# A change to a kernel

A Trainium2 kernel in Tile. Each change is traced through the code before it is run; then its result is given, and at the end why.

## The inputs

From the reference program:

~~~python
D_MODEL = 1024
BATCH = 1
SEQ = 1024
DEPTH = 2
N_MIXERS = 2
SSD_D_INNER = 2 * D_MODEL
SSD_HEAD_DIM = 64
SSD_N_HEADS = SSD_D_INNER // SSD_HEAD_DIM
SSD_N_GROUPS = 4
SSD_HEADS_PER_GROUP = SSD_N_HEADS // SSD_N_GROUPS
SSD_D_STATE = 128
SSD_D_CONV = 4
SSD_CHUNK = 128
SSD_CONV_DIM = SSD_D_INNER + 2 * SSD_N_GROUPS * SSD_D_STATE
SSD_D_IN_PROJ = SSD_D_INNER + SSD_CONV_DIM + SSD_N_HEADS
ATT_HEAD_DIM = 64
ATT_HEADS_PER_GROUP = 8
ATT_PATTERNS = ((128, 1), (512, 4), (2048, 16))
ATT_N_GROUPS = len(ATT_PATTERNS)
ATT_QKV_DIM = ATT_N_GROUPS * 3 * ATT_HEADS_PER_GROUP * ATT_HEAD_DIM
ATT_OUT_DIM = ATT_HEADS_PER_GROUP * ATT_HEAD_DIM
ROPE_THETA = 500000.0
ROPE_DIM = ATT_HEAD_DIM // 4
MOE_N_GROUPS = 4
MOE_EXPERTS_PER_GROUP = 8
MOE_N_EXPERTS = MOE_N_GROUPS * MOE_EXPERTS_PER_GROUP
MOE_TOP_K = 2
MOE_HIDDEN = 512
MOE_BLOCK = 128
DEEPNORM_ALPHA = (2 * DEPTH) ** 0.25
DEEPNORM_BETA = (8 * DEPTH) ** -0.25
LN_EPS = 1e-5
RMS_EPS = 1e-5
NEG_INF = -1e30
~~~

The reference program's inputs, by name, type and shape:

~~~text
x: float32 [1, 1024, 1024]
positions: int32 [1, 1024]
ssd_w_in: float32 [1, 1024, 5152]
ssd_conv_w: float32 [1, 4, 3072]
ssd_conv_b: float32 [1, 3072]
ssd_dt_bias: float32 [1, 32]
ssd_a_log: float32 [1, 32]
ssd_d: float32 [1, 32]
ssd_norm_w: float32 [1, 2048]
ssd_w_out: float32 [1, 2048, 1024]
attn_w_qkv: float32 [1, 1024, 4608]
attn_w_o: float32 [1, 512, 1024]
ln_g: float32 [2, 2, 1024]
ln_b: float32 [2, 2, 1024]
moe_w_router_group: float32 [2, 1024, 4]
moe_b_router_group: float32 [2, 4]
moe_w_router_expert: float32 [2, 1024, 32]
moe_b_router_expert: float32 [2, 32]
moe_w_gate: float32 [2, 32, 1024, 512]
moe_w_up: float32 [2, 32, 1024, 512]
moe_w_down: float32 [2, 32, 512, 1024]
~~~

## The kernel

This version passes the check below. Parts that the changes do not touch are left out, as marked.

~~~python
import math
from contextlib import ExitStack
import numpy as np
import concourse.bass as bass
import concourse.tile as tile
from concourse import mybir
from concourse.masks import make_identity
from concourse._compat import with_exitstack
F32 = mybir.dt.float32
F32R = mybir.dt.float32r
I32 = mybir.dt.int32
BF = mybir.dt.bfloat16
# ... lines 13 to 15 left out
PSUM = bass.MemoryType.PSUM
DRAM = bass.MemoryType.DRAM
P = 128
D = 1024
T = 1024
NT = T // P
KD = D // P
NH = 32
INNER = 2048
CONVD = 3072
ALPHA = 4.0 ** 0.25
EPS = 1e-5
LAG = 1
# ... lines 29 to 34 stand in the diff
    t0, step = run
    return dap(ap, t0 * per * width + base, [[step * per * width, P], [1, width]])
class Pools:
    def __init__(self, rest, **names):
        self.rest, self.names = rest, names
    def tile(self, shape, dtype, name, **kw):
        return self.names.get(name, self.rest).tile(shape, dtype, name=name, **kw)
class Threads:
# ... lines 43 to 47 left out
    def run(self):
        while self.live:
            best = None
            for it in self.live:
                if it[2] is not None and not it[2]():
# ... lines 53 to 57 left out
                if best is None or it[1] < best[1]:
                    best = it
            assert best is not None, "every thread waits"
# ... lines 61 to 71 left out
class Common:
    def __init__(self, nc, pool):
# ... lines 74 to 80 left out
        nc.gpsimd.affine_select(out=self.striu_b, in_=self.ones_b, compare_op=ALU.is_gt, fill=0.0, base=0,
                                pattern=[[1, P]], channel_multiplier=-1)
        self.down = pool.tile([P, 12], F32, name="down")
        nc.gpsimd.iota(self.down[:, 0:4], pattern=[[-1, 4]], base=4, channel_multiplier=0,
                       allow_small_or_imprecise_dtypes=True)
        nc.gpsimd.iota(self.down[:, 4:12], pattern=[[-1, 8]], base=8, channel_multiplier=0,
# ... lines 87 to 89 left out
        self.iotap = pool.tile([P, P], F32, name="iotap")
        nc.gpsimd.iota(self.iotap, pattern=[[1, P]], base=0, channel_multiplier=0,
                       allow_small_or_imprecise_dtypes=True)
        self.iota = self.iotap[:, 0:32]
        self.triu = pool.tile([P, P], F32, name="triu")
        nc.gpsimd.affine_select(out=self.triu, in_=self.ones, compare_op=ALU.is_ge, fill=0.0, base=0,
                                pattern=[[1, P]], channel_multiplier=-1)
def split(nc, hi, lo, src):
    nc.scalar.activation(hi, src, AF.Copy)
    nc.vector.tensor_sub(lo, src, hi.bitcast(F32))
def mm3(nc, out, sh, sl, mh, ml, first, last):
    nc.tensor.matmul(out, lhsT=sh, rhs=mh, start=first, stop=False)
    nc.tensor.matmul(out, lhsT=sh, rhs=ml, start=False, stop=False)
    nc.tensor.matmul(out, lhsT=sl, rhs=mh, start=False, stop=last)
def layer_norm(nc, cm, pool, dst, src, g, b, last=False):
    st = pool.tile([P, 2, 6], F32, name="ln_st", bufs=2)
    for i in range(2):
        nc.vector.bn_stats(st[:, i, :], src[:, i * 512:(i + 1) * 512])
# ... lines 108 to 111 left out
    if last:
        nc.vector.scalar_tensor_tensor(src, src, mv[:, 0:1], g, op0=ALU.subtract, op1=ALU.mult)
        nc.vector.scalar_tensor_tensor(dst, src, mv[:, 3:4], b, op0=ALU.mult, op1=ALU.add)
        return
    nc.vector.scalar_tensor_tensor(mv[:, 2:3], mv[:, 0:1], -1.0, mv[:, 3:4], op0=ALU.mult, op1=ALU.mult)
    nc.scalar.activation(src, src, AF.Identity, scale=mv[:, 3:4], bias=mv[:, 2:3])
    nc.vector.tensor_mul(src, src, g)
    nc.gpsimd.tensor_tensor(dst, src, b, op=ALU.add)
def ssd_phase(tc, cm, x, w_in, conv_w, conv_b, dt_bias, a_log, d_skip, norm_w, w_out, ln_g, ln_b, router):
# ... lines 121 to 125 left out
    with ctx:
        cp = ctx.enter_context(tc.tile_pool(name="a_const", bufs=1, reuse_waits="tile"))
        lp = ctx.enter_context(tc.tile_pool(name="a_late", bufs=2, reuse_waits="tile"))
        ep = ctx.enter_context(tc.tile_pool(name="a_early", bufs=2, reuse_waits="tile"))
        sp = ctx.enter_context(tc.tile_pool(name="a_scan", bufs=2, reuse_waits="tile"))
        sp = Pools(sp, **{n: lp for n in "acc yh yl rs rstd ln_st ln_mv".split()},
                   **{n: ep for n in "BT CT xs zs cv_t cv_v".split()})
        wp = Pools(ep, xth=lp, xtl=lp)
        dr = ctx.enter_context(tc.tile_pool(name="a_dram", bufs=1, space=DRAM))
        ps = ctx.enter_context(tc.tile_pool(name="a_ps", bufs=1, reuse_waits="tile", space=PSUM))
        def pmm(shape, name="mm", bufs=3):
            return ps.tile(shape, F32, name=name, bufs=bufs)
        cw = cp.tile([P, P], F32, name="cw")
        rows = sp.tile([P, P], F32, name="cv_t", bufs=2)
        nc.gpsimd.memset(rows, 0.0)
        nc.sync.dma_start(rows[0:96], conv_w.rearrange("j (t p) -> (j t) p", p=P))
        nc.sync.dma_start(rows[96:120], conv_b.rearrange("(t p) -> t p", p=P))
        pt = pmm([P, 512], "tr", 1)
        nc.tensor.transpose(pt[:, :P], rows, cm.ident)
        nc.scalar.activation(cw, pt[:, :P], AF.Copy, scale=0.5)
# ... lines 146 to 148 left out
        pt = pmm([P, 512], "tr", 1)
        nc.tensor.transpose(pt[:, :16], rows2, cm.ident[:16, :16])
        nc.scalar.activation(nwt, pt[:, :16], AF.Copy)
# ... lines 152 to 162 left out
        lng = cp.tile([P, D], F32, name="lng")
        nc.gpsimd.dma_start(lng, dap(ln_g, 0, [[0, P], [1, D]]))
        lnb = cp.tile([P, D], F32, name="lnb")
        nc.gpsimd.dma_start(lnb, dap(ln_b, 0, [[0, P], [1, D]]))
        wdr = sp.tile([P, KD, NH], F32, name="cv_v", bufs=2)
        nc.sync.dma_start(wdr, w_in[:, 5120:5152].rearrange("(k p) n -> p k n", p=P))
        wdh = cp.tile([P, KD, NH], F32R, name="wdh")
        wdl = cp.tile([P, KD, NH], F32R, name="wdl")
# ... lines 171 to 174 left out
        def prep(h):
            xh = wp.tile([P, KD, 512], F32R, name="xth", bufs=1)
            xl = wp.tile([P, KD, 512], F32R, name="xtl", bufs=1)
            st["x", h] = (xh, xl)
            for c in range(4):
                xt = sp.tile([P, D], F32, name="E", bufs=2)
                nc.sync.dma_start(xt, x[(4 * h + c) * P:(4 * h + c + 1) * P, :])
                for q in range(2):
                    pt = pmm([P, 4, P], "tr", 1)
                    for k in range(4):
                        nc.tensor.transpose(pt[:, k, :], xt[:, (4 * q + k) * P:(4 * q + k + 1) * P], cm.ident)
                    split(nc, xh[:, 4 * q:4 * q + 4, c * P:(c + 1) * P],
                          xl[:, 4 * q:4 * q + 4, c * P:(c + 1) * P], pt)
                    yield 500, 0
        def times(h):
            xh, xl = st["x", h]
            N4 = [P, 4, NH]
            pd = pmm([NH, 512], "sm", 1)
            for k in range(KD):
                mm3(nc, pd, wdh[:, k, :], wdl[:, k, :], xh[:, k, :], xl[:, k, :], k == 0, k == KD - 1)
# ... lines 195 to 200 left out
            def small(name, **kw):
# ... lines 202 to 241 left out
        def load(src):
            wr = wp.tile([P, src.shape[0] // P, src.shape[1]], F32, name="wr", bufs=3)
            nc.sync.dma_start(wr, src.rearrange("(k p) n -> p k n", p=P))
            return wr
        def wsplit(wr):
            wh = wp.tile(list(wr.shape), F32R, name="wh", bufs=2)
            wl = wp.tile(list(wr.shape), F32R, name="wl", bufs=2)
            split(nc, wh, wl, wr)
            return wh, wl
        def scaled(g, ns):
            wr = load(w_out[512 * g:512 * g + 512, ns])
# ... lines 253 to 256 left out
        def ftile(h, w):
            xh, xl = st["x", h]
            wh, wl = w
# ... lines 260 to 291 left out
        def out_unit(h, g, n, w):
            ns = slice(n * 256, (n + 1) * 256)
            wh, wl = w
# ... lines 295 to 305 left out
        def stream():
# ... lines 307 to 321 left out
            def raw(i):
                if i >= len(gemms):
                    return None
                u = gemms[i]
                if u[0] == "out":
                    return scaled(u[2], slice(u[3] * 256, u[3] * 256 + 256))
                c0 = 512 * u[2] + u[3] * P if u[0] == "z" else INNER + u[3] * P
                return load(w_in[:, c0:c0 + P])
            raws = {0: raw(0), 1: raw(1)}
# ... lines 331 to 367 left out
        def scan(h, g, lat):
# ... lines 369 to 379 left out
            S = {}
            def front(c):
                cc = slice(c * P, (c + 1) * P)
# ... lines 383 to 392 left out
                px = pmm([P, 4, P], "tr", 1)
# ... lines 394 to 398 left out
                nc.vector.tensor_tensor(xr, px.rearrange("p f (s q) -> p (f s) q", s=2),
                                        dt[:, c, gh, None].to_broadcast([P, 8, 64]), op=ALU.mult)
# ... lines 401 to 403 left out
                if not (h == 1 and c == 3):
                    xrd = sp.tile([P, 8, 64], F32, name="xrd", bufs=2)
                    nc.gpsimd.tensor_tensor(xrd, xr, dte[:, c, gh, None].to_broadcast([P, 8, 64]), op=ALU.mult)
                for e in range(8):
                    nc.scalar.activation(E[:, e, :], E[:, e, :], AF.Relu, scale=-1.0,
                                         bias=cs[:, c, 8 * g + e:8 * g + e + 1])
                nc.scalar.activation(E, E, AF.Exp, scale=-1.0)
                nc.vector.tensor_tensor(E, E, cb[:, None, :].to_broadcast([P, 8, P]), op=ALU.mult)
                S[c] = E, ecs, zc, xr, xrd
            def middle(c):
                cc = slice(c * P, (c + 1) * P)
                E, ecs, zc, xr, xrd = S[c]
                first = h == 0 and c == 0
                if xrd is not None:
                    pst = pmm([P, 512], "st", 1)
                    nc.tensor.matmul(pst, lhsT=Bt[:, c, :], rhs=xrd, start=True, stop=True)
                if not first:
# ... lines 421 to 428 left out
                if first:
                    nc.vector.tensor_copy(H[g], pst)
                elif xrd is not None:
                    H3 = H[g].rearrange("p (e q) -> p e q", e=8)
                    nc.gpsimd.tensor_tensor(H3, H3, dec[:, c, gh, None].to_broadcast([P, 8, 64]), op=ALU.mult)
                    nc.vector.tensor_tensor(H[g], H[g], pst, op=ALU.add)
                y = sp.tile([P, 4, P], F32, name="y", bufs=2)
                if not first:
# ... lines 437 to 441 left out
                if not first:
# ... lines 443 to 451 left out
                S[c] = yh, yl, sq
            def back(c):
                yh, yl, sq = S.pop(c)
                pr = pmm([P, 1], "sm", 1)
                nc.tensor.matmul(pr, lhsT=sq[:, 0], rhs=onesm[:, 0:1], start=True, stop=True)
                rs = sp.tile([P, 1], F32, name="rs", bufs=2)
                nc.scalar.activation(rs, pr, AF.Copy, bias=4 * EPS)
                rstd = sp.tile([P, 1], F32, name="rstd", bufs=10)
                nc.gpsimd.tensor_tensor(rstd, rs, cm.mhalf, op=ALU.pow)
                Y.append((yh, yl, rstd))
# ... lines 462 to 471 left out
        def done(h, c):
            a = acc[h, c]
            layer_norm(nc, cm, sp, a, a, lng, lnb, h == 1)
            yield 0, 7000
            yield from st["emit"](4 * h + c, a, lambda: sp.tile([P, 4, P], F32, name="yh", bufs=5),
                                  lambda: pmm([P, 4, P], "tr", 1), lambda s: pmm(s, "sm", 1), cp)
        def last_weights():
            wh = wp.tile([P, 4, D], F32R, name="xth", bufs=1)
            wl = wp.tile([P, 4, D], F32R, name="xtl", bufs=1)
            for n in range(4):
                ns = slice(n * 256, (n + 1) * 256)
                split(nc, wh[:, :, ns], wl[:, :, ns], scaled(3, ns))
            return wh, wl
        def last(c, wh, wl):
            yield lambda: len(st["y", 1, 3]) > c and "streamed" in st
            yh, yl, rstd = st["y", 1, 3][c]
            for n in range(2):
                ns = slice(n * 512, (n + 1) * 512)
                po = pmm([P, 512])
                for k in range(4):
                    mm3(nc, po, yh[:, k, :], yl[:, k, :], wh[:, k, ns], wl[:, k, ns], k == 0, k == 3)
# ... lines 493 to 509 left out
class Router:
    def __init__(self, tc, cm, pool, keep, dram, layer, runs, w_rg, b_rg, w_re, b_re):
        nc = tc.nc
        self.tc, self.nc, self.cm, self.pool, self.runs = tc, nc, cm, pool, runs
        wr = pool.tile([P, KD, 36], F32, name=f"rw{layer}")
        nc.sync.dma_start(wr[:, :, 0:4], w_rg.rearrange("(k p) n -> p k n", p=P))
        nc.sync.dma_start(wr[:, :, 4:36], w_re.rearrange("(k p) n -> p k n", p=P))
        self.w = wr
# ... lines 518 to 521 left out
        self.lg = pool.tile([P, NT, 36], F32, name=f"lg{layer}")
        self.gates = keep.tile([P, 2, NT], F32, name=f"gates{layer}")
        self.X = dram.tile([T, D], F32, name=f"X{layer}")
        self.rid = pool.tile([P, NT, 2], F32, name=f"rid{layer}")
        for i, (t0, step) in enumerate(runs):
            nc.gpsimd.iota(self.rid[:, i, :], pattern=[[1, 2]], base=2 * t0 + 1, channel_multiplier=2 * step,
                           allow_small_or_imprecise_dtypes=True)
        self.acc = pool.tile([P, 32], F32, name=f"acc{layer}")
        self.key = pool.tile([P, 2, NT], F32, name=f"key{layer}")
        self.prefix = pool.tile([P, 9, 32], BF, name=f"prefix{layer}")
        nc.gpsimd.memset(self.prefix[:, 0, :], 0.0)
    def tile(self, i, a, half, pt, pl):
        nc = self.nc
        nc.sync.dma_start(token_rows(self.X, self.runs[i], D), a)
        hs = []
        for q in range(2):
            p = pt()
# ... lines 539 to 545 stand in the diff
            hs.append(h)
        yield 900, 1500
        lg = pl([P, 36])
        for k in range(KD):
            nc.tensor.matmul(lg, lhsT=hs[k // 4][:, k % 4, :], rhs=self.w[:, k, :], start=k == 0, stop=k == KD - 1)
        nc.vector.tensor_tensor(self.lg[:, i, :], lg, self.bias, op=ALU.add)
        yield 1700, 6000
    def group(self, i0, n, tmp, half, pp):
        nc, cm = self.nc, self.cm
        V = nc.vector
# ... lines 556 to 561 left out
        def b4(a, m):
            return a[:, :, None].to_broadcast([P, n, m])
        def first(vals, mx, down, m):
            k = t(m)
            V.tensor_tensor(k, vals, b4(mx, m), op=ALU.is_equal)
            V.tensor_tensor(k, k, down[:, None, :].to_broadcast([P, n, m]), op=ALU.mult)
            mk = t()
            V.tensor_reduce(mk, k, axis=AX.X, op=ALU.max)
            V.tensor_tensor(k, k, b4(mk, m), op=ALU.is_equal)
            return k
        gm = t()
        V.tensor_reduce(gm, gl, axis=AX.X, op=ALU.max)
        ohg = first(gl, gm, cm.down[:, 0:4], 4)
        s4 = t(4, 8)
        V.tensor_tensor(s4, el, ohg[:, :, :, None].to_broadcast([P, n, 4, 8]), op=ALU.mult)
# ... lines 577 to 579 left out
        V.tensor_reduce(m1, sel, axis=AX.X, op=ALU.max)
        oh1 = first(sel, m1, cm.down[:, 4:12], 8)
# ... lines 582 to 584 left out
        V.tensor_reduce(m2, sel2, axis=AX.X, op=ALU.max)
        oh2 = first(sel2, m2, cm.down[:, 4:12], 8)
        A = []
        for oh in (oh1, oh2):
            a = t(4, 8)
            V.tensor_tensor(a, ohg[:, :, :, None].to_broadcast([P, n, 4, 8]),
                            oh[:, :, None, :].to_broadcast([P, n, 4, 8]), op=ALU.mult)
            A.append(a.rearrange("p i g e -> p i (g e)"))
        Ab = tmp.tile([P, 4, 32], BF, name="rAb", bufs=1)[:, :n]
        V.tensor_tensor(Ab, A[0], A[1], op=ALU.add)
# ... lines 595 to 600 left out
        oc, R = [], []
        for k in range(2):
# ... lines 603 to 606 left out
            oc.append(half()[:, :n])
            V.tensor_tensor(oc[k], cm.iotap[:, None, :].to_broadcast([P, n, P]), b4(sl, P), op=ALU.is_equal)
            R.append(f)
            V.tensor_tensor(f, A[k], self.rid[:, i0:i0 + n, k, None].to_broadcast([P, n, 32]), op=ALU.mult)
        pi = t(32)
        V.scalar_tensor_tensor(pi, cm.iota[:, None, :].to_broadcast([P, n, 32]), 1024.0, pos, op0=ALU.mult, op1=ALU.add)
        yield 0, 2000
        pr = pp([P, 32])
        for k in range(2):
            for i in range(n):
                nc.tensor.matmul(pr, lhsT=oc[k][:, i, :], rhs=R[k][:, i, :], start=k + i == 0, stop=k == 1 and i == n - 1)
        if i0:
            V.tensor_tensor(self.acc, self.acc, pr, op=ALU.add)
        else:
            V.tensor_copy(self.acc, pr)
        for k in range(2):
            V.tensor_tensor(A[k], A[k], pi, op=ALU.mult)
            V.tensor_reduce(self.key[:, k, i0:i0 + n], A[k], axis=AX.X, op=ALU.add)
        ge = t(4)
        V.tensor_tensor(ge, gl, b4(gm, 4), op=ALU.subtract)
        nc.scalar.activation(ge, ge, AF.Exp)
        gw = t()
        V.tensor_reduce(gw, ge, axis=AX.X, op=ALU.add)
        V.reciprocal(gw, gw)
        ee = t(8)
        V.tensor_tensor(ee, sel, b4(m1, 8), op=ALU.subtract)
        nc.scalar.activation(ee, ee, AF.Exp)
        es = t()
        V.tensor_reduce(es, ee, axis=AX.X, op=ALU.add)
        V.reciprocal(es, es)
        V.tensor_tensor(ee, ee, b4(es, 8), op=ALU.mult)
        pw = []
        for oh in (oh1, oh2):
# ... lines 640 to 642 left out
            pw.append(w)
        sm = t()
        V.tensor_tensor(sm, pw[0], pw[1], op=ALU.add)
        V.reciprocal(sm, sm)
        V.tensor_tensor(sm, sm, gw, op=ALU.mult)
        for k in range(2):
            V.tensor_tensor(self.gates[:, k, i0:i0 + n], pw[k], sm, op=ALU.mult)
    def overflow(self, tmp, pp):
        nc, cm, V = self.nc, self.cm, self.nc.vector
# ... lines 652 to 655 left out
        V.tensor_scalar(gt, cm.iota[0:32, 1:8], 128.0, None, op0=ALU.mult)
        V.tensor_tensor(gt, gt, pc[:, 0:1].to_broadcast([32, 7]), op=ALU.is_lt)
        V.tensor_reduce(ex, gt, axis=AX.X, op=ALU.add)
        pc2 = pp([32, 2])
        nc.tensor.matmul(pc2[:, 0:1], lhsT=cm.triu[0:32, 0:32], rhs=ex, start=True, stop=True)
        M = tmp.tile([32, 33], F32, name="ov_m", bufs=1)
        V.tensor_tensor(M[:, 0:16], cm.iota[0:32, 0:16], pc2[:, 0:1].to_broadcast([32, 16]), op=ALU.is_ge)
        V.tensor_tensor(M[:, 16:32], M[:, 0:16], ex.to_broadcast([32, 16]), op=ALU.mult)
# ... lines 664 to 672 stand in the diff
        V.tensor_scalar(base, base, 128.0, None, op0=ALU.mult)
        return tab, base
    def rows(self, dst, tok, acc, tmp):
        V = self.nc.vector
        V.tensor_scalar(tmp, acc, 0.0, 2.0 * T + 1, op0=ALU.is_equal, op1=ALU.mult)
        V.scalar_tensor_tensor(dst, tmp, -1.0, acc, op0=ALU.add, op1=ALU.add)
        V.tensor_single_scalar(tok, dst, 1, op=ALU.arith_shift_right)
class Moe:
    def __init__(self, tc, cm, rt, layer, w_gate, w_up, w_down, ln_g, ln_b):
        self.tc, self.cm, self.rt, self.layer = tc, cm, rt, layer
        self.w_gate, self.w_up, self.w_down, self.ln_g, self.ln_b = w_gate, w_up, w_down, ln_g, ln_b
        self.scope = ExitStack()
    def run(self, extra=lambda tmp: None):
        tc, cm, rt = self.tc, self.cm, self.rt
        nc = tc.nc
        w_gate, w_up, w_down = self.w_gate, self.w_up, self.w_down
        self.kp = kp = self.scope.enter_context(tc.tile_pool(name=f"m_keep{self.layer}", bufs=1, reuse_waits="tile",
                                                             side="right"))
        dr = self.scope.enter_context(tc.tile_pool(name=f"m_dram{self.layer}", bufs=1, space=DRAM))
        ctx = ExitStack()
        sp = ctx.enter_context(tc.tile_pool(name="m_s", bufs=2, reuse_waits="tile"))
        hp = ctx.enter_context(tc.tile_pool(name="m_h", bufs=3, reuse_waits="tile"))
        wp = ctx.enter_context(tc.tile_pool(name="m_w", bufs=6, reuse_waits="tile"))
# ... lines 696 to 716 stand in the diff
        def gather(g, tok):
# ... lines 718 to 727 stand in the diff
            for q in range(2):
                pt = ps.tile([P, 4, P], F32, name="tr")
# ... lines 730 to 749 stand in the diff
            hh = sp.tile([P, 4, P], F32R, name="hh")
# ... lines 751 to 832 stand in the diff
TWO_PI = 2 * math.pi
def perm_rows(g, j):
    if g == 0:
        return [(0, j * P, 1, P)]
    if g == 1:
        return [(0, (j // 4) * 512 + j % 4, 4, P)]
    return [(0, 2 * j, 16, 64), (64, 2 * j + 1, 16, 64)]
class Rope:
    def __init__(self, tc, pool, tmp, positions):
        nc = tc.nc
        V = nc.vector
        pos = tmp[:, 0:24].bitcast(I32).rearrange("p (g j) -> p g j", g=3)
        nc.sync.dma_start(pos[:, 0, :], dap(positions, 0, [[1, P], [P, NT]]))
        nc.sync.dma_start(pos[:, 1, :], dap(positions, 0, [[4, P], [512, 2], [1, 4]]))
        for r in range(2):
            nc.sync.dma_start(pos[64 * r:64 * r + 64, 2, :], dap(positions, r, [[16, 64], [2, NT]]))
# ... lines 849 to 854 left out
        kk = tmp[:, 256:448].rearrange("p (a b) -> p a b", b=8)
        magic = 1.5 * 2.0 ** 23
        V.tensor_scalar(kk, ang, 1.0 / TWO_PI, magic, op0=ALU.mult, op1=ALU.add)
        V.tensor_scalar(kk, kk, magic, None, op0=ALU.subtract)
# ... lines 859 to 861 left out
        for cc in (c1, c2, c3):
            V.scalar_tensor_tensor(ang, kk, -cc, ang, op0=ALU.mult, op1=ALU.add)
# ... lines 864 to 868 left out
        V.scalar_tensor_tensor(kk, ang, -1.0, ang, op0=ALU.mult, op1=ALU.min)
        V.tensor_scalar(kk, kk, math.pi / 2, None, op0=ALU.add)
        nc.scalar.activation(self.cos, kk, AF.Sin)
        self.mask = mask = pool.tile([P, 2 * P], F32, name="mask")
        nc.gpsimd.memset(mask, 0.0)
        nc.gpsimd.affine_select(out=mask[:, 0:P], in_=mask[:, 0:P], compare_op=ALU.is_ge, fill=-1e30, base=0,
                                pattern=[[1, P]], channel_multiplier=-1)
        nc.gpsimd.affine_select(out=mask[:, P:], in_=mask[:, P:], compare_op=ALU.is_ge, fill=-1e30, base=0,
# ... lines 877 to 880 left out
def attn_phase(tc, cm, rope_, xd, before, w_qkv, w_o, ln_g, ln_b, runs, emit):
    nc = tc.nc
    w_qkv, w_o = w_qkv[0], w_o[0]
    V = nc.vector
    cosb, sinb, mask, mask2 = rope_.cos, rope_.sin, rope_.mask, rope_.mask2
    ctx = ExitStack()
    with ctx:
        wp = ctx.enter_context(tc.tile_pool(name="c_w", bufs=2, reuse_waits="tile"))
        xp = ctx.enter_context(tc.tile_pool(name="c_x", bufs=2, reuse_waits="tile"))
        dr = ctx.enter_context(tc.tile_pool(name="c_dram", bufs=1, space=DRAM))
        ps = ctx.enter_context(tc.tile_pool(name="c_ps", bufs=1, reuse_waits="tile", space=PSUM))
        sp = Pools(None, **{n: wp for n in "xt qk u1 u2 qt".split()}, **{n: xp for n in "xh xl kt".split()})
        late = {}
        def pmm(shape, name="mm", bufs=2):
            return ps.tile(shape, F32, name=name, bufs=bufs)
        def open_late():
            before.scope.close()
            cp = ctx.enter_context(tc.tile_pool(name="c_const", bufs=1, reuse_waits="tile", side="right"))
            sp.rest = ctx.enter_context(tc.tile_pool(name="c_late", bufs=2, reuse_waits="tile", side="right"))
            sp.names["mt"] = cp
            lng = cp.tile([P, D], F32, name="lng")
            nc.sync.dma_start(lng, dap(ln_g, 0, [[0, P], [1, D]]))
            lnb = cp.tile([P, D], F32, name="lnb")
            nc.sync.dma_start(lnb, dap(ln_b, 0, [[0, P], [1, D]]))
            late["ln"], late["tmp"] = (lng, lnb), cp
        od = dr.tile([2, T, 512], F32, name="od")
        mld = dr.tile([2, T, 16], F32, name="mld")
        def load(src):
            wr = wp.tile([P, src.shape[0] // P, src.shape[1]], F32, name="wr", bufs=2)
            nc.sync.dma_start(wr, src.rearrange("(k p) n -> p k n", p=P))
            return wr
        def weights(src):
            wr = load(src)
            wh = wp.tile(list(wr.shape), F32R, name="wh", bufs=2)
            wl = wp.tile(list(wr.shape), F32R, name="wl", bufs=2)
            split(nc, wh, wl, wr)
            return wh, wl
        KT, VT, QT, XS = {}, {}, {}, {}
# ... lines 919 to 921 left out
        def prep(g, j, xt=None):
            if xt is None:
                xt = sp.tile([P, D], F32, name="xt", bufs=4)
                for p0, t0, step, n in perm_rows(g, j):
                    nc.sync.dma_start(xt[p0:p0 + n, :], dap(xd, t0 * D, [[step * D, n], [1, D]]))
            xh = sp.tile([P, KD, P], F32R, name="xh", bufs=4)
            xl = sp.tile([P, KD, P], F32R, name="xl", bufs=4)
            for q in range(2):
                pt = pmm([P, 4, P], "tr", 2)
                for k in range(4):
                    nc.tensor.transpose(pt[:, k, :], xt[:, (4 * q + k) * P:(4 * q + k + 1) * P], cm.ident)
                split(nc, xh[:, 4 * q:4 * q + 4, :], xl[:, 4 * q:4 * q + 4, :], pt)
            XS[g, j] = xh, xl
        def rope(g, j, pq):
            r = sp.tile([P, 4, 64], F32, name="qk", bufs=3)
            nc.scalar.activation(r, pq.rearrange("p (a b) -> p a b", a=4), AF.Copy)
# ... lines 938 to 940 left out
            V.tensor_tensor(u1, r4, cosb[:, 8 * g + j, None, None, :].to_broadcast([P, 4, 2, 8]), op=ALU.mult)
            for z in range(2):
                V.tensor_tensor(u2[:, :, z, :], r4[:, :, 1 - z, :],
                                sinb[:, 8 * g + j, z, None, :].to_broadcast([P, 4, 8]), op=ALU.mult)
            V.tensor_tensor(r4, u1, u2, op=ALU.add)
            return r
        def flip(dst, n, r):
            pt = pmm([P, 2, P], "tr", 2)
            for i in range(2):
                nc.tensor.transpose(pt[:, i, :], r[:, 2 * i:2 * i + 2, :].rearrange("p a b -> p (a b)"), cm.ident)
            V.tensor_copy(dst[:, 2 * n:2 * n + 2, :], pt)
        def stream():
            pieces = [(i, s, n) for i in range(6) for s in (1, 0, 2) for n in range(2)]
            def piece(k):
                if k < len(pieces):
                    i, s, n = pieces[k]
                    c0 = (3 * steps[i][0] + s) * 512 + n * 256
# ... lines 958 to 968 stand in the diff
                wh, wl = nxt
                nxt = piece(k + 1)
                for c in range(4):
                    j = 4 * h + c
                    xh, xl = XS[g, j]
# ... lines 974 to 979 stand in the diff
                        nc.scalar.activation(VT[g, j][:, n * 256:(n + 1) * 256], pq, AF.Copy)
                    else:
                        dst = KT if s == 1 else QT
                        if n == 0:
                            dst[g, j] = sp.tile([P, 4, P], F32, name="kt" if s == 1 else "qt", bufs=8 if s == 1 else 5)
                        pend.append((dst[g, j], n, rope(g, j, pq)))
                    while len(pend) > (LAG if s != 2 else 0):
                        flip(*pend.pop(0))
                    if s == 2 and n == 1 and i < 5:
                        g2, h2 = steps[i + 1]
                        for cc in {1: (0,), 2: (1,), 3: (2, 3)}.get(c, ()):
                            prep(g2, 4 * h2 + cc)
# ... lines 992 to 994 left out
            for n in range(2):
                w = nxt
                nxt = piece(len(pieces) + 1) if n == 0 else None
# ... lines 998 to 1003 left out
            wo = [weights(w_o[:, n * 512:(n + 1) * 512]) for n in range(2)]
            for c in range(4, 8):
                threads.add(tail(c, wo), 0)
        def out(i, n, wh, wl):
            ns = slice(n * 512, (n + 1) * 512)
            po = pmm([P, 512])
            m = M[i]
            for k in range(4):
                mm3(nc, po, m[:, k, :], m[:, 4 + k, :], wh[:, k, :], wl[:, k, :], k == 0, k == 3)
            if n == 0:
                A[i] = sp.tile([P, D], F32, name="xt", bufs=4)
                nc.sync.dma_start(A[i], token_rows(xd, runs[i], D))
            V.scalar_tensor_tensor(A[i][:, ns], A[i][:, ns], ALPHA, po, op0=ALU.mult, op1=ALU.add)
        def finish(i):
            layer_norm(nc, cm, sp, A[i], A[i], *late["ln"], i > 3)
            yield 0, 7000
            yield from emit(i, A[i], lambda: sp.tile([P, 4, P], F32, name="s", bufs=4),
                            lambda: pmm([P, 4, P], "tr", 2), lambda s: pmm(s, "mm", 2), late["tmp"])
# ... lines 1022 to 1027 left out
        def attend(i):
# ... lines 1029 to 1036 left out
            def scores(u):
# ... lines 1038 to 1051 left out
                pS = pmm([P, 2, nk], "S", 3)
                a = slice(64 * z, 64 * z + 64)
# ... lines 1054 to 1058 left out
                for m in range(2):
                    hd = 4 * hq + 2 * m + z
                    V.tensor_tensor_reduce(out=s_[:, m, :], in0=pS[:, m, :], in1=msk, scale=1.0, scalar=-3e38,
                                           op0=ALU.add, op1=ALU.max, accum_out=ml[:, hd:hd + 1])
                    V.tensor_scalar(nm[:, hd:hd + 1], ml[:, hd:hd + 1], -0.125, None, op0=ALU.mult)
                    nc.scalar.activation(s_[:, m, :], s_[:, m, :], AF.Exp, scale=0.125,
# ... lines 1065 to 1067 left out
            def turn(u):
                c, hq, z = u
                s_ = soft.pop(u)
                nk = s_.shape[-1]
                pt = pmm([P, 2, nk], "tr", 2)
# ... lines 1073 to 1076 left out
                if z:
                    nc.scalar.activation(pT, pt, AF.Copy)
# ... lines 1079 to 1081 left out
            def values(u):
                c, hq, z = u
                j, blocks = info(c)
                pT = pTs.pop(u)
# ... lines 1086 to 1094 left out
                if hq == 1 and z == 1:
                    o = sp.tile([P, 512], F32, name="o", bufs=2)
                    nc.scalar.activation(o, pv, AF.Copy)
# ... lines 1098 to 1114 left out
        def merge(i):
            ob, mlb, o, ml = O0.pop(i)
# ... lines 1117 to 1120 left out
            V.tensor_tensor(e[:, 0:2], mlb[:, :, 0:8], mx[:, None, :].to_broadcast([P, 2, 8]), op=ALU.subtract)
            V.tensor_tensor(e[:, 2], ml[:, 0:8], mx, op=ALU.subtract)
            nc.scalar.activation(e, e, AF.Exp, scale=0.125)
# ... lines 1124 to 1128 left out
            V.tensor_tensor(e, e, mx[:, None, :].to_broadcast([P, 3, 8]), op=ALU.mult)
            o3 = o.rearrange("p (h d) -> p h d", d=64)
            nc.gpsimd.tensor_tensor(o3, o3, e[:, 2, :, None].to_broadcast([P, 8, 64]), op=ALU.mult)
            o4 = ob.rearrange("p g (h d) -> p (g h) d", d=64)
            V.tensor_tensor(o4, o4, e[:, 0:2].rearrange("p g h -> p (g h)")[:, :, None].to_broadcast([P, 16, 64]),
# ... lines 1134 to 1137 left out
            pt = pmm([P, 4, P], "tr", 2)
            for k in range(4):
                nc.tensor.transpose(pt[:, k, :], ob[:, 0, k * P:(k + 1) * P], cm.ident)
            m = sp.tile([P, KD, P], F32R, name="mt", bufs=4)
# ... lines 1142 to 1151 left out
def route(rt):
    def emit(i, a, half, pt, pl, tmp):
        yield from rt.tile(i, a, half, pt, pl)
        rt.seen.add(i)
        if i in GROUPS:
            i0, n = GROUPS[i]
            yield lambda: all(k in rt.seen for k in range(i0 + n))
            yield from rt.group(*GROUPS[i], tmp, half, pl)
    return emit
@with_exitstack
def kernel_body(ctx, tc, x, positions, ssd_w_in, ssd_conv_w, ssd_conv_b, ssd_dt_bias, ssd_a_log, ssd_d,
# ... lines 1163 to 1166 left out
    cp = ctx.enter_context(tc.tile_pool(name="common", bufs=1))
    first = ExitStack()
    rp = first.enter_context(tc.tile_pool(name="router0", bufs=1))
    dr = ctx.enter_context(tc.tile_pool(name="scratch", bufs=1, space=DRAM))
    cm = Common(nc, cp)
    x2 = dr.tile([T, D], F32, name="x2")
    runs = ([(i * P, 1) for i in range(NT)], [(512 * (i // 4) + i % 4, 4) for i in range(NT)])
    rt = []
    def router(layer, pool):
        rt.append(Router(tc, cm, pool, cp, dr, layer, runs[layer], moe_w_router_group[layer], moe_b_router_group[layer],
                         moe_w_router_expert[layer], moe_b_router_expert[layer]))
        return route(rt[layer])
    def moe(layer):
        return Moe(tc, cm, rt[layer], layer, moe_w_gate[layer], moe_w_up[layer], moe_w_down[layer], ln_g[layer, 1],
                   ln_b[layer, 1])
    ssd_phase(tc, cm, x, ssd_w_in, ssd_conv_w, ssd_conv_b, ssd_dt_bias, ssd_a_log, ssd_d, ssd_norm_w, ssd_w_out,
              ln_g[0, 0], ln_b[0, 0], lambda: router(0, rp))
    sp = ctx.enter_context(tc.tile_pool(name="second", bufs=1, reuse_waits="tile", side="right"))
    made = []
    m = moe(0)
    m.run(lambda tmp: made.extend([Rope(tc, sp, tmp, positions), router(1, sp)]))
    first.close()
    attn_phase(tc, cm, made[0], x2, m, attn_w_qkv, attn_w_o, ln_g[1, 0], ln_b[1, 0], runs[1], made[1])
# ... lines 1190 to 1196 stand in the diff
        'moe_w_router_expert', 'moe_b_router_expert', 'moe_w_gate', 'moe_w_up', 'moe_w_down']
_OUTS = [((1, 1024, 1024), 'float32')]
def kernel(**inputs):
    import concourse.bacc as _bacc
    import concourse.tile as _tile
    from concourse import mybir as _mybir
    from concourse.bass_utils import run_bass_kernel_spmd as _run
    nc = _bacc.Bacc("TRN2", target_bir_lowering=False, num_devices=1)
    arrays, args = {}, []
    for name in _INS:
        a = np.ascontiguousarray(inputs[name])
        arrays[f"in_{name}_dram"] = a
        args.append(nc.dram_tensor(f"in_{name}_dram", a.shape, _mybir.dt.from_np(a.dtype), kind="ExternalInput").ap())
    for i, (shape, dtype) in enumerate(_OUTS):
        dt = _mybir.dt.from_np(np.dtype(dtype))
        args.append(nc.dram_tensor(f"out_{i}_dram", shape, dt, kind="ExternalOutput").ap())
# ... lines 1213 to 1216 left out
~~~

## The check

Each version is built for the chip and then run in the instruction-level simulator with its race detector on. The run must end, and the outputs must be finite and agree with the reference within bounds. A version can fail by a data race, a semaphore race, a deadlock, NaN or inf, wrong values, a read of memory that it has not written, or a refusal by the build. The simulator fills memory that was never written with NaN and refuses most reads of bytes that still belong to an earlier tile. Tile gives a tile its slot at its first write; tiles of one tag take their slots in the order in which the code first writes them, while other ready work may be reordered; a deadlock over slots is found when the kernel is built.

## Change 1, to the kernel above

~~~diff
--- before.py
+++ after.py
@@ -29,6 +29,7 @@
 ATT_LAT = 1000
 SCAN_LAT = 4500
 LAST_LAT = 2500
+OVER = 8
 def dap(ap, off, dims):
     return bass.AP(tensor=ap.tensor, offset=ap.offset + off, ap=[list(d) for d in dims])
 def token_rows(ap, run, width, per=1, base=0):
@@ -539,7 +540,7 @@
             for k in range(4):
                 nc.tensor.transpose(p[:, k, :], a[:, (4 * q + k) * P:(4 * q + k + 1) * P], self.cm.ident)
             h = half()
-            if q:
+            if q or i > 3:
                 nc.scalar.activation(h, p, AF.Copy)
             else:
                 nc.vector.tensor_copy(h, p)
@@ -664,9 +665,10 @@
         V.tensor_copy(M[:, 32:33], ex)
         pr = pp([P, 33])
         nc.tensor.matmul(pr, lhsT=cm.ones[0:32, :], rhs=M, start=True, stop=True)
-        tab = self.pool.tile([P, 33], I32, name="ov_tab")
+        tab = self.pool.tile([P, 34], I32, name="ov_tab")
         V.tensor_scalar(tab[:, 0:16], pr[:, 0:16], 31.0, None, op0=ALU.min)
         V.tensor_copy(tab[:, 32:33], pr[:, 32:33])
+        V.tensor_scalar(tab[:, 33:34], pr[:, 32:33], 1.0, 0.0, op0=ALU.subtract, op1=ALU.max)
         base = self.pool.tile([P, 16], F32, name="ov_base")
         V.scalar_tensor_tensor(base, pr[:, 16:32], -1.0, cm.iota[:, 1:17], op0=ALU.mult, op1=ALU.add)
         V.scalar_tensor_tensor(base, pr[:, 0:16], 8.0, base, op0=ALU.mult, op1=ALU.add)
@@ -696,21 +698,21 @@
         ps = ctx.enter_context(tc.tile_pool(name="m_ps", bufs=2, reuse_waits="tile", space=PSUM))
         self.Y = Y = dr.tile([2 * T, D], F32, name="Y")
         G = [sp.tile([P, D], F32, name=f"G{i}", bufs=1) for i in range(2)]
-        self.lng = kp.tile([P, D], F32, name="lng", bufs=1)
-        self.lnb = kp.tile([P, D], F32, name="lnb", bufs=1)
         self.yt = lambda: kp.tile([P, D], F32, name="yt", bufs=3)
-        n_pre = [0]
-        def pre(m=4):
-            n_pre[0] += 1
-            return kp.tile([P, 2048], F32, name=f"pre{n_pre[0] % m}", bufs=1)
-        def raw(src, ahead=False):
-            wr = pre(2) if ahead else wp.tile([P, 2048], F32, name="wr")
-            nc.sync.dma_start(wr.rearrange("p (k n) -> p k n", n=src.shape[-1]), src)
+        spare = [0]
+        def raw(src, small=False, **kw):
+            if small:
+                n = ("yt", "lng", "yt", "lnb", "yt")[spare[0] % 5]
+                wr = kp.tile([P, 1024], F32, name=n, bufs=3 if n == "yt" else 1)
+                spare[0] += 1
+            else:
+                wr = wp.tile([P, 2048], F32, name="wr")
+            nc.sync.dma_start(wr.rearrange("p (k n) -> p k n", n=src.shape[-1]), src, **kw)
             return wr
         def weights(src, wr, to=None):
             if isinstance(wr, tuple):
                 return wr
-            wh, wl = to or [hp.tile([P, 2048], F32R, name=n) for n in ("wh", "wl")]
+            wh, wl = to or [hp.tile(list(wr.shape), F32R, name=n) for n in ("wh", "wl")]
             split(nc, wh, wl, wr)
             n = src.shape[-1]
             return wh.rearrange("p (k n) -> p k n", n=n), wl.rearrange("p (k n) -> p k n", n=n)
@@ -718,10 +720,12 @@
             nc.gpsimd.indirect_dma_start(out=g, out_offset=None, in_=rt.X[:, :],
                                          in_offset=bass.IndirectOffsetOnAxis(ap=tok, axis=0),
                                          bounds_check=T - 1, oob_is_err=False)
-        def parts(wg, wu, wd):
-            up = [w.rearrange("(p k) n -> p k n", k=KD)[:, 4 * q:4 * q + 4, :] for w in (wg, wu) for q in range(2)]
-            return up + [wd.rearrange("(k p) n -> p k n", p=P)[:, 2 * q:2 * q + 2, :] for q in range(2)]
-        def up(g, srcs, raws):
+        def parts(wg, wu, wd, m=4):
+            up = [w.rearrange("(p k) n -> p k n", k=KD)[:, q:q + m, :] for w in (wg, wu) for q in range(0, KD, m)]
+            m //= 2
+            down = [wd.rearrange("(k p) n -> p k n", p=P)[:, q:q + m, :] for q in range(0, 4, m)]
+            return list(zip(up, [None] * len(up))), list(zip(down, [None] * len(down)))
+        def up(g, pieces):
             g = g.rearrange("t (p k) -> t k p", k=KD)
             xh = sp.tile([P, KD, P], F32R, name="xh")
             xl = sp.tile([P, KD, P], F32R, name="xl")
@@ -730,20 +734,19 @@
                 for k in range(4):
                     nc.tensor.transpose(pt[:, k, :], g[:, 4 * q + k, :], cm.ident)
                 split(nc, xh[:, 4 * q:4 * q + 4, :], xl[:, 4 * q:4 * q + 4, :], pt)
-            pg = []
-            for i in range(2):
-                p = ps.tile([P, 512], F32, name="gu")
-                for q in range(2):
-                    wh, wl = weights(srcs[2 * i + q], raws[2 * i + q])
-                    for k in range(4):
-                        kk = 4 * q + k
-                        mm3(nc, p, xh[:, kk, :], xl[:, kk, :], wh[:, k, :], wl[:, k, :], kk == 0, kk == 7)
-                pg.append(p)
+            pg = [ps.tile([P, 512], F32, name="gu") for _ in range(2)]
+            n = 0
+            for src, wr in pieces:
+                wh, wl = weights(src, wr)
+                for k in range(src.shape[1]):
+                    i, kk = divmod(n, KD)
+                    mm3(nc, pg[i], xh[:, kk, :], xl[:, kk, :], wh[:, k, :], wl[:, k, :], kk == 0, kk == KD - 1)
+                    n += 1
             h = sp.tile([P, 512], F32, name="h")
             nc.scalar.activation(h, pg[0], AF.Silu)
             nc.vector.tensor_mul(h, h, pg[1])
             return h
-        def down(h, srcs, raws, row):
+        def down(h, pieces, row):
             pt = ps.tile([P, 4, P], F32, name="tr")
             for k in range(4):
                 nc.tensor.transpose(pt[:, k, :], h[:, k * P:(k + 1) * P], cm.ident)
@@ -751,82 +754,112 @@
             hl = sp.tile([P, 4, P], F32R, name="hl")
             split(nc, hh, hl, pt)
             p = [ps.tile([P, 512], F32, name="dn") for _ in range(2)]
-            for q in range(2):
-                wh, wl = weights(srcs[q], raws[q])
-                for k in range(2):
-                    kk = 2 * q + k
+            kk = 0
+            for src, wr in pieces:
+                wh, wl = weights(src, wr)
+                for k in range(src.shape[1]):
                     for n in range(2):
                         ns = slice(512 * n, 512 * n + 512)
                         mm3(nc, p[n], hh[:, kk, :], hl[:, kk, :], wh[:, k, ns], wl[:, k, ns], kk == 0, kk == 3)
+                    kk += 1
             y = sp.tile([P, D], F32, name="y")
             nc.scalar.activation(y[:, 0:512], p[0], AF.Copy)
             nc.vector.tensor_copy(y[:, 512:1024], p[1])
             return nc.gpsimd.indirect_dma_start(out=Y[:, :], out_offset=bass.IndirectOffsetOnAxis(ap=row, axis=0),
                                                 in_=y, in_offset=None, bounds_check=2 * T - 1, oob_is_err=False)
         for g in G:
-            nc.vector.memset(g, 0.0)
-        S, R, hs = {}, {}, {}
-        S[0] = parts(w_gate[0], w_up[0], w_down[0])
-        R[0] = [raw(s) for s in S[0]]
+            nc.gpsimd.memset(g, 0.0)
+        def load(pieces, *slots, **kw):
+            for i in slots:
+                pieces[i] = (pieces[i][0], raw(pieces[i][0], **kw))
+        def place(v, names=("ov_row", "ov_tok")):
+            key = sp.tile([P, 2 * NT], F32, name="ov_key", bufs=1)
+            nc.vector.tensor_tensor(key, rt.key.rearrange("p k i -> p (k i)"), base[:, v].to_broadcast([P, 2 * NT]),
+                                    op=ALU.subtract)
+            pr = ps.tile([P, 1], F32, name="tr")
+            for j in range(0, 2 * NT, 4):
+                oc = sp.tile([P, 4, P], F32, name="h")
+                nc.vector.tensor_tensor(oc, cm.iotap[:, None, :].to_broadcast([P, 4, P]),
+                                        key[:, j:j + 4, None].to_broadcast([P, 4, P]), op=ALU.is_equal)
+                for i in range(j, j + 4):
+                    k, t = divmod(i, NT)
+                    nc.tensor.matmul(pr, lhsT=oc[:, i - j, :], rhs=rt.rid[:, t, k:k + 1], start=i == 0,
+                                     stop=i == 2 * NT - 1)
+            row, tok = [sp.tile([P, 1], I32, name=n, bufs=1) for n in names]
+            rt.rows(row, tok, pr, sp.tile([P, 1], F32, name="ov_f", bufs=1))
+            return row, tok
+        def of_expert(e):
+            return [w[bass.ds(e, 1)].rearrange("o a b -> (o a) b") for w in (w_gate, w_up, w_down)]
+        U, W, hs = {}, {}, {}
+        U[0], W[0] = parts(w_gate[0], w_up[0], w_down[0])
+        U[1], W[1] = parts(w_gate[1], w_up[1], w_down[1])
+        load(U[0], 0, 1, 2, 3)
+        load(W[0], 0, 1)
+        for i in range(2):
+            U[0][i] = (U[0][i][0], weights(*U[0][i], [kp.tile([P, 2048], F32R, name=f"pre{2 * i + z}") for z in range(2)]))
+        load(U[1], 0, 1)
         tab, base = rt.overflow(sp, lambda s: ps.tile(s, F32, name="tr"))
         rows = sp.tile([P, 32], I32, name="rows", bufs=1)
         toks = sp.tile([P, 32], I32, name="toks", bufs=1)
         rt.rows(rows, toks, rt.acc, sp.tile([P, 32], F32, name="rows_f", bufs=1))
         gather(G[0], toks[:, 0:1])
-        W0 = weights(S[0][0], R[0][0], [kp.tile([P, 2048], F32R, name=f"pre{i}", bufs=1) for i in (2, 3)])
-        n_over = nc.values_load(tab[0:1, 32:33], min_val=0, max_val=16)
-        with tc.For_i(0, n_over, 1) as v:
-            e = nc.sync.value_load(tab[0:1, bass.ds(v, 1)], min_val=0, max_val=31)
-            key = sp.tile([P, 2 * NT], F32, name="ov_key", bufs=1)
-            nc.vector.tensor_tensor(key, rt.key.rearrange("p k i -> p (k i)"),
-                                    base[:, bass.ds(v, 1)].to_broadcast([P, 2 * NT]), op=ALU.subtract)
-            pr = ps.tile([P, 1], F32, name="tr")
-            for k in range(2):
-                for i in range(NT):
-                    oc = sp.tile([P, P], F32, name="h")
-                    j = k * NT + i
-                    nc.vector.tensor_tensor(oc, cm.iotap, key[:, j:j + 1].to_broadcast([P, P]), op=ALU.is_equal)
-                    nc.tensor.matmul(pr, lhsT=oc, rhs=rt.rid[:, i, k:k + 1], start=j == 0, stop=j == 2 * NT - 1)
-            row = sp.tile([P, 1], I32, name="row", bufs=1)
-            tok = sp.tile([P, 1], I32, name="tok", bufs=1)
-            rt.rows(row, tok, pr, sp.tile([P, 1], F32, name="row_f", bufs=1))
+        n_rest = nc.values_load(tab[0:1, 33:34], min_val=0, max_val=15)
+        with tc.For_i(0, n_rest, 1) as v:
+            e = nc.sync.value_load(tab[0:1, bass.ds(v + 1, 1)], min_val=0, max_val=31)
+            row, tok = place(bass.ds(v + 1, 1))
             gather(G[1], tok)
-            srcs = parts(*[w[bass.ds(e, 1)].rearrange("o a b -> (o a) b") for w in (w_gate, w_up, w_down)])
-            raws = [raw(s, True) for s in srcs]
-            down(up(G[1], srcs[:4], raws[:4]), srcs[4:], raws[4:], row)
+            u, w = parts(*of_expert(e), m=2)
+            load(u, *range(len(u)), small=True)
+            load(w, *range(len(w)), small=True)
+            down(up(G[1], u), w, row)
+        n_over = nc.sync.value_load(tab[0:1, 32:33], min_val=0, max_val=16)
+        e_over = nc.sync.value_load(tab[0:1, 0:1], min_val=0, max_val=31)
+        order = [*range(OVER), 32, *range(OVER, 32)]
+        spots = {e: (rows[:, e:e + 1], toks[:, e:e + 1]) for e in range(32)}
+        kw = {e: {} for e in range(32)}
+        kw[32] = dict(cond=n_over > 0)
+        U[32], W[32] = parts(*of_expert(e_over))
         self.xa = {}
-        for e in range(33):
-            if e < 32:
-                if e:
-                    gather(G[e % 2], toks[:, e:e + 1])
-                    S[e] = parts(w_gate[e], w_up[e], w_down[e])
-                    R[e] = [raw(s) for s in S[e][:4]]
-                else:
-                    R[0][0] = W0
-                hs[e] = up(G[e % 2], S[e][:4], R[e][:4])
-            if e == 2:
+        for n in range(34):
+            if n == 2:
+                spots[32] = place(slice(0, 1), ("row1", "tok1"))
+            if n < 33:
+                e = order[n]
+                if n:
+                    gather(G[n % 2], spots[e][1])
+                    if e not in U:
+                        U[e], W[e] = parts(w_gate[e], w_up[e], w_down[e])
+                    load(U[e], *[i for i in range(4) if U[e][i][1] is None], **kw[e])
+                hs[e] = up(G[n % 2], U[e])
+            if n == 2:
+                self.lng, self.lnb = [kp.tile([P, D], F32, name=n) for n in ("lng", "lnb")]
                 nc.sync.dma_start(self.lng, dap(self.ln_g, 0, [[0, P], [1, D]]))
                 nc.sync.dma_start(self.lnb, dap(self.ln_b, 0, [[0, P], [1, D]]))
-            if e == 4:
+            if n == 4:
                 extra(sp.tile([P, D], F32, name="y"))
-            if 8 <= e < 24 and e % 2 == 0:
-                i = (e - 8) // 2
+            if 8 <= n < 24 and n % 2 == 0:
+                i = (n - 8) // 2
                 if i % 2 == 0:
-                    t = pre().rearrange("p (i d) -> p i d", i=2)
+                    t = kp.tile([P, 2, D], F32, name=f"pre{i // 2}")
                     self.xa[i], self.xa[i + 1] = t[:, 0], t[:, 1]
                 nc.sync.dma_start(self.xa[i], token_rows(rt.X, rt.runs[i], D))
                 nc.scalar.activation(self.xa[i], self.xa[i], AF.Copy, scale=ALPHA)
-            if e:
-                if e > 1:
-                    R[e - 1] += [raw(s) for s in S[e - 1][4:]]
-                down(hs.pop(e - 1), S[e - 1][4:], R.pop(e - 1)[4:], rows[:, e - 1:e])
+            if n:
+                e = order[n - 1]
+                load(W[e], *[i for i in range(2) if W[e][i][1] is None], **kw[e])
+                down(hs.pop(e), W[e], spots[e][0])
         ctx.close()
-    def combine(self, i, store):
+    def combine(self, i, store, first=False):
         nc, rt, a = self.tc.nc, self.rt, self.xa[i]
         for k in range(2):
             y = self.yt()
+            gate = rt.gates[:, k, i:i + 1]
             nc.sync.dma_start(y, token_rows(self.Y, rt.runs[i], D, 2, k * D))
-            nc.vector.scalar_tensor_tensor(a, y, rt.gates[:, k, i:i + 1], a, op0=ALU.mult, op1=ALU.add)
+            if k or first:
+                nc.vector.scalar_tensor_tensor(a, y, gate, a, op0=ALU.mult, op1=ALU.add)
+            else:
+                nc.scalar.activation(y, y, AF.Copy, scale=gate)
+                nc.gpsimd.tensor_tensor(a, a, y, op=ALU.add)
         layer_norm(nc, self.cm, self.kp, a, a, self.lng, self.lnb, True)
         nc.sync.dma_start(token_rows(store, rt.runs[i], D), a)
         return a
@@ -958,11 +991,8 @@
                     return weights(w_qkv[:, c0:c0 + 256])
                 return weights(w_o[:, (k - len(pieces)) * 512:(k - len(pieces) + 1) * 512])
             nxt = piece(0)
-            for c in range(NT):
-                a = before.combine(c, xd)
-                if c < 4:
-                    prep(0, c, a)
-            open_late()
+            for c in range(4):
+                prep(0, c, before.combine(c, xd, c < 2))
             pend = []
             for k, (i, s, n) in enumerate(pieces):
                 g, h = steps[i]
@@ -974,6 +1004,10 @@
                     pq = pmm([P, 256])
                     for kk in range(KD):
                         mm3(nc, pq, xh[:, kk, :], xl[:, kk, :], wh[:, kk, :], wl[:, kk, :], kk == 0, kk == KD - 1)
+                    if k == 1:
+                        before.combine(4 + c, xd)
+                        if c == 3:
+                            open_late()
                     if s == 2:
                         if n == 0:
                             VT[g, j] = sp.tile([P, 512], F32, name="vt", bufs=8)
@@ -1190,7 +1224,7 @@
     m = moe(1)
     m.run()
     for i in range(NT):
-        m.combine(i, out[0])
+        m.combine(i, out[0], i == 0)
     m.scope.close()
 _INS = ['x', 'positions', 'ssd_w_in', 'ssd_conv_w', 'ssd_conv_b', 'ssd_dt_bias', 'ssd_a_log', 'ssd_d', 'ssd_norm_w',
         'ssd_w_out', 'attn_w_qkv', 'attn_w_o', 'ln_g', 'ln_b', 'moe_w_router_group', 'moe_b_router_group',
~~~

### Trace

1. Hunks in order.
- `OVER = 8`: the position of the overflow block in the expert order.
- `Router.tile`: the PSUM copy moves to ScalarE for `i > 3`.
- `overflow`: `tab` becomes [P, 34]; column 33 gets max(total − 1, 0).
- `Moe.run` head: `lng`/`lnb` are created later; `raw(small=True)` takes [P, 1024] tiles from `kp` under tags yt, lng, yt, lnb, yt.
- `weights`: shape from `wr`. `parts(m)`, `up` and `down` walk lists of pieces; both `gu` tiles are made up front.
- Body: memset on GpSimd, new `place`, early loads into `wr` and early splits into `pre0..3`, a loop over `n_rest`, conditional loads for block 32, 34 static trips.
- `combine(first)`: a ScalarE/GpSimd path. `stream`: combines 4..7 and `open_late` move into piece `k == 1`. Last hunk: the `first` flag.

2. `tab`. The added line reads `pr[:, 32:33]`, its one PSUM tensor input, and writes I32 SBUF. `M[:, 32:33] = ex`, summed by `ones`, is the number of overflow blocks. With total 0, `n_rest` = 0; with total 16, it is 15, which matches `max_val=15`. In the loop `ds(v + 1, 1)` runs over 1..15, inside `tab[:, 0:16]` and `base` [P, 16]. Slot 0 is left to block 32, so every slot is served once.

3. Pieces. With m=4, `up` has 4 pieces of [P, 4, 512] = 2048 elements, and `down` has 2 of [P, 2, 1024]. With m=2, there are 8 of [P, 2, 512] and 4 of [P, 1, 1024], each 1024 elements, matching the small tile. In `up`, n runs 0..15: `divmod(0,8)` = (0,0) starts `pg[0]`, n=7 stops it, n=8 starts `pg[1]`, n=15 stops it. Gate pieces precede up pieces. In `down`, kk runs 0..3 either way. Tag `gu` has 2 slots for 2 tiles, and both are read only after n=15.

4. Does `wr` (6 slots) deadlock before the loop? `U[0]` takes 4 and `W[0]` 2, which is 6. `weights(..., pre0..3)` splits `U[0][0]` and `U[0][1]`, which frees two slots, and `load(U[1], 0, 1)` takes those. The splits need only `pre0..3`, one slot each under `kp` bufs=1. Six are then held across the loop, whose loads all pass `small=True` and need no `wr` slot.

5. Small tags in the loop. The 12 loads rotate yt, lng, yt, lnb, yt, yt, lng, yt, lnb, yt, yt, lng. That gives 7 yt on 3 slots, 3 lng and 2 lnb on 1 slot each. Load 5 needs load 0's slot, load 6 load 1's, load 8 load 3's, load 11 load 6's. Each waits on the split of a piece five earlier, and splits run in piece order through `wh`/`wl` (3 slots), released by `mm3`. All waits point backwards. No other yt, lng or lnb tile lives then, because `self.lng` is created at n == 2.

6. `wr` in the static trips. At n=0, `up` consumes `U[0][2]`, `U[0][3]`; held are `W[0]` (2) and `U[1][0:2]` (2). At n=1, `U[1][2:4]` loads into the two freed slots; `up` frees four; `load(W[0])` has an empty list; `down` frees two. From n=2 each trip loads 4 and then 2, each consumed in the same trip. At n=33 only `down` of `order[32]` = 31 runs. `order` has 33 entries and covers 0..31 and 32. `xa` tiles take `pre0..3` at n = 8, 12, 16, 20, after `up(0)` has read them.

7. `place`. Tag `h` holds `hs` across trips, so can `oc` starve it? At n == 2, `hs[order[1]]` holds one of the 2 slots (`hs[0]` was consumed at n=1). The four `oc` tiles, [P, 4, P] = 2 KiB like `h`, pass through the other slot, each released by its four matmuls. Then `hs[2]` takes it. `pr` holds one `tr` slot until `rt.rows` reads it. Index i = k·NT + t matches `(k i)` of `key`; start at i=0, stop at 15. `row1`/`tok1` are separate tags, live until n=9 and n=8.

8. Block 32 with overflow. `cond` is true, the loads run with `e_over`, and `base[:, 0:1]` selects the rows as the old trip v=0 did. `G[n % 2]` at n=8 is `G[0]`, memset and gathered earlier.

9. Block 32 without overflow. `tab[0]` = min(32, 31) = 31 and `base[0]` = (1 − 0 + 8·32)·128 = 32896. Keys are at most 31·1024 + 1023 = 32767, so none matches. `pr` = 0, row = 2049 − 1 = 2048 and tok = 1024, both beyond `bounds_check` and skipped. With `cond` false the six `wr` tiles receive no data, yet `split` reads them. That would be a read of an earlier tile's bytes. The mean load is 2048/32 = 64 rows per expert, so this depends on whether any expert exceeds 128 on these inputs. How a skipped DMA counts in the simulator: the Trainium skill does not say. The scatter to `Y` is dropped, so stale values cannot reach the output. This stays an open risk.

10. Register use. `n_over` and `e_over` are loaded on `nc.sync`, the engine that issues every `raw` DMA. `tab` was written before the loop.

11. `combine`. ScalarE scales `y` in place with a [P, 1] fp32 pointer. GpSimd adds `a + y`, all SBUF, so no PSUM operand. The result is a + gate·y as before. `Y` rows are written by scatters on the tracked tile `Y`.

12. Moved combines. The pieces are k=0 (i0, s1, n0), k=1 (i0, s1, n1), and so on. At k=1, c=0..3 combines tiles 4..7, and `open_late` closes `kp` after tile 7. Names used before that are xh, xl, qk, u1, u2 and kt, all in `wp`/`xp`; `vt` first needs `sp.rest` at k=4. `prep` reads `xd` from k=5 and `out` later, after all eight stores in code order. `kp` already coexisted with `wp` and `xp`. `threads.run` picks other threads by lines that are left out, so whether `attend` can start before k=1 is not shown; it needs Q and V tiles from k ≥ 2.

13. Space and the rest. `kp` keeps 4×8 + 5×4 KiB; the new tags are a few bytes. The Router copy is legal on ScalarE, PSUM to SBUF. The GpSimd memset targets SBUF and is ordered before the gathers through the tile dependency on `G`.

14. Weighing. The slot rotations in steps 4 to 7 close, and indices and shapes agree. The riskiest new access is `split` reading `wr` after `cond=n_over > 0` loads. It is harmless when an overflow exists. Otherwise the output is protected by row 2048 against `bounds_check=2 * T - 1`, but the stale read may be refused (G). No fault is certain on the printed lines, so the forecast is a pass with moderate confidence.

Verdict before the run: it passes the check (chance of passing: 60 in 100).

### Result

The version read memory that it had not written, or went out of bounds.

~~~text
RuntimeError: Attempt to read data for sbuf tensor wr_10167 (id: 1415) accessed memory that's potentially conflicting with
  - wr_10018 (line 709, id: 1391)
~~~

## Trying a fix

Step 9 found this fault: with `cond=n_over > 0` false, block 32's `wr` tile, here wr_10167, gets no bytes, and `split` reads those of wr_10018, allocated at line 709. The repair must write each such tile unconditionally before its conditional load.

~~~diff
--- before.py
+++ after.py
@@ -708,4 +708,6 @@
             else:
                 wr = wp.tile([P, 2048], F32, name="wr")
+            if kw:
+                nc.gpsimd.memset(wr, 0.0)
             nc.sync.dma_start(wr.rearrange("p (k n) -> p k n", n=src.shape[-1]), src, **kw)
             return wr
~~~

Only block 32 passes a non-empty `kw`, so its six tiles are zeroed whole before the load that may be skipped. `split` then reads zeros, and row 2048 keeps the result out of `Y`. No tile or slot is added, and the memset waits only for earlier splits. The remaining risk is how a skipped DMA carries the order from the memset to `split`, or a later fault in `combine` that the stop hid. Chance of passing: 82 in 100.

The patched version passed the check.

The pass confirms that the six zeroed tiles close the refused read and that no later fault, `combine` included, fails this check; the patched version was not run on a chip. The patch gives `split` written bytes to read, but it only quiets the check: without overflow the products of block 32 are dropped with or without the memset, and with overflow the load writes the same bytes over the zeros. The memset runs in both cases, and each conditional load waits for it. The try said that the repair must write each tile; skipping all of block 32's work, `split` and the matmuls included, together with the load would also avoid the read, though that was not run. The printed code shows no other conditional load to mend.

## Why change 1 failed

The rule that decides the case is in the check's text: for most reads, `split`'s here among them, a tile's bytes must be written under its own name before they are read, whatever becomes of the result. Before the change, `tc.For_i(0, n_over, 1)` skipped load and split together.

By the code only the checker objects to the stale read: without overflow the row is above `bounds_check=2 * T - 1` with `oob_is_err=False`, so the products are not scattered into `Y` (not run on a chip).

The trace in hindsight. Step 9 reached the fault and then ended on "This stays an open risk", because it did not know whether any expert exceeds 128 rows or how the simulator counts a skipped DMA. The check's own text gives the refusal: the simulator refuses most reads of bytes that still belong to an earlier tile. That a skipped load does not make the bytes the new tile's is shown by the message together with the patched run.

Step 14 softened this to "may be refused" and gave weight to the bounds check, which protects `Y` but not the read. It left open whether the inputs overflow and still forecast a pass.

The printed code pointed the other way. `m.run` is called for both layers, so avoiding the stale read needed `n_over > 0` in each, meaning an expert above 128 rows against a mean of 64. One layer without overflow was enough for the refusal.

To carry over. When work moves out of a loop that may run zero times and only its load gets a `cond=`, check who writes the tile under its name when the condition is false, in every layer that runs the code. A result that is dropped later does not excuse the read in the simulator.
